# A change to a kernel

A Trainium2 kernel in Tile. Each change is traced through the code before it is run; then its result is given, and at the end why.

## The inputs

From the reference program:

~~~python
D_MODEL = 1024
BATCH = 1
SEQ = 512
DEPTH = 2
GRID_W = 64
CTX_LEN = 256
N_MIXERS = 4
HEAD_DIM = 64
ATTN_SCALE = HEAD_DIM ** -0.5
ROPE_THETA = 10000.0
NORM_EPS = 1e-6
Q_BLOCK = 128
N_MOD = 6
DA_HEADS = D_MODEL // (2 * HEAD_DIM)
NA_HEADS = D_MODEL // HEAD_DIM
NA_ROWS_MAX = 8
NA_COLS = 16
LRU_WIDTH = D_MODEL
LRU_BLOCK = 256
LRU_BLOCKS = LRU_WIDTH // LRU_BLOCK
LRU_CONV = 4
LRU_C = 8.0
GQA_Q_HEADS = D_MODEL // HEAD_DIM
GQA_KV_HEADS = GQA_Q_HEADS // 4
D_FF = 4 * D_MODEL
kernel_name = 'hybrid_interleaved_diffusion_block'
~~~

The reference program's inputs, by name, type and shape:

~~~text
x: float32 [1, 512, 1024]
c: float32 [1, 1024]
ctx: float32 [1, 256, 1024]
c_ctx: float32 [1024]
norm1_g: float32 [2, 1024]
norm2_g: float32 [2, 1024]
w_mod: float32 [2, 1024, 6144]
b_mod: float32 [2, 6144]
w_mlp1: float32 [2, 1024, 4096]
w_mlp2: float32 [2, 4096, 1024]
a_w_qkv: float32 [1, 1024, 3072]
a_q_norm_g: float32 [1, 64]
a_k_norm_g: float32 [1, 64]
a_lambda_q1: float32 [1, 64]
a_lambda_k1: float32 [1, 64]
a_lambda_q2: float32 [1, 64]
a_lambda_k2: float32 [1, 64]
a_subln_g: float32 [1, 128]
a_w_o: float32 [1, 1024, 1024]
b_w_qkv: float32 [1, 1024, 3072]
b_q_norm_g: float32 [1, 64]
b_k_norm_g: float32 [1, 64]
b_rpb: float32 [1, 16, 15, 31]
b_w_o: float32 [1, 1024, 1024]
c_w_in: float32 [0, 1024, 2048]
c_conv_w: float32 [0, 4, 1024]
c_conv_b: float32 [0, 1024]
c_fwd_w_a: float32 [0, 4, 256, 256]
c_fwd_b_a: float32 [0, 1024]
c_fwd_w_x: float32 [0, 4, 256, 256]
c_fwd_b_x: float32 [0, 1024]
c_fwd_lam: float32 [0, 1024]
c_bwd_w_a: float32 [0, 4, 256, 256]
c_bwd_b_a: float32 [0, 1024]
c_bwd_w_x: float32 [0, 4, 256, 256]
c_bwd_b_x: float32 [0, 1024]
c_bwd_lam: float32 [0, 1024]
c_w_o: float32 [0, 1024, 1024]
d_w_qkv: float32 [0, 1024, 1536]
d_q_norm_g: float32 [0, 64]
d_k_norm_g: float32 [0, 64]
d_w_o: float32 [0, 1024, 1024]
~~~

## The kernel

This version passes the check below. Parts that the changes do not touch are left out, as marked.

~~~python
import math
from contextlib import ExitStack, contextmanager
import numpy as np
import concourse.bass as bass
import concourse.tile as tile
from concourse import mybir
from concourse.masks import make_identity
F32 = mybir.dt.float32
F32R = mybir.dt.float32r
AF = mybir.ActivationFunctionType
ALU = mybir.AluOpType
AX = mybir.AxisListType.X
PSUM = bass.MemoryType.PSUM
DRAM = bass.MemoryType.DRAM
P = 128
D = 1024
KT = 8
NCTX = 256
NLAT = 512
T = NCTX + NLAT
NT = T // P
HEADS0 = 8
GROUPS1 = 8
NFF = 32
EPS = 1e-6
LAM_INIT = 0.8 - 0.6 * math.exp(-0.3 * 0)
NEG = -1e30
# ... lines 28 to 38 stand in the diff
PS_ATTN1 = dict(B=2, S=3, A=3)
PS_MLP1 = dict(D0=1, A=2, B=2, D1=1)
PASSES = ((0, 0), (0, 1), (1, 0))
class Block:
    def __init__(self, tc, ctx, a):
        self.tc = tc
        self.nc = tc.nc
        self.a = a
        self.n = 0
        pool = lambda name, bufs, **kw: ctx.enter_context(tc.tile_pool(name=name, bufs=bufs, **kw))
        self.const = pool("const", 1)
        self.wpool = pool("wpool", 5)
# ... lines 51 to 57 stand in the diff
    def pst(self, tag, shape=(P, 512)):
        self.n += 1
        return self.psum[tag].tile(list(shape), F32, tag=tag, name=f"P{tag}{self.n}", bufs=self.pbufs[tag])
    @contextmanager
    def psum_phase(self, name, **banks):
        with ExitStack() as st:
            self.psum, self.pbufs = {}, {}
            for tag, n in banks.items():
                self.psum[tag] = st.enter_context(
                    self.tc.tile_pool(name=name + tag, bufs=n, space=PSUM, reuse_waits="tile"))
                self.pbufs[tag] = n
            yield
# ... lines 70 to 72 left out
    def wload(self, src, n, tile=None, eng=None):
        nc = self.nc
        raw = self.rpool.tile([P, 1024], F32, tag="R", name=self._name("R"))[:, :n]
        nc.sync.dma_start(raw, src)
        w = tile
        if w is None:
            w = self.wpool.tile([P, 2, 1024], F32R, tag="W", name=self._name("W"))
        nc.scalar.activation(w[:, 0, :n], raw, AF.Copy)
        (eng or nc.gpsimd).tensor_sub(w[:, 1, :n], raw, w[:, 0, :n].bitcast(F32))
        return w
    def mod_load(self, l, n, early=False):
        src = self.a["wmod"][l, n]
        if early:
            w = self.wpool.tile([P, 2048], F32, tag="W", name=self._name("W"))
            self.nc.sync.dma_start(w, src)
            ws = [w]
        else:
            ws = [self.rpool.tile([P, 1024], F32, tag="R", name=self._name("R")) for s in range(2)]
            for s in range(2):
                self.nc.sync.dma_start(ws[s], src[:, 1024 * s:1024 * s + 1024])
        return l, n, [w[:, o:o + 256] for w in ws for o in range(0, w.shape[1], 256)]
    def setup(self):
        nc, a, c = self.nc, self.a, self.const
        self.ident = c.tile([P, P], F32, name="ident")
        make_identity(nc, self.ident)
        cv = c.tile([P, KT, 2], F32, name="cv")
        nc.sync.dma_start(cv, a["cv"])
        self.sel = c.tile([P, 32], F32, name="sel")
        nc.scalar.dma_start(self.sel, a["sel"])
        self.bT = c.tile([P, 2, 6, KT], F32, name="bT")
        nc.scalar.dma_start(self.bT, a["bmodT"])
        self.gT = c.tile([P, 2, 2, KT], F32, name="gT")
# ... lines 105 to 110 stand in the diff
        nc.scalar.activation(e, cv, AF.Exp, scale=-1.0)
        nc.vector.tensor_scalar_add(e, e, 1.0)
        r = self.sbt('SA', [P, KT, 2])
        nc.vector.reciprocal(r, e)
        nc.vector.tensor_mul(self.silu[:, :, 0:2], cv, r)
        self.mA = c.tile([P, 2, 2, KT, 2], F32, name="mA")
        self.mB = c.tile([P, 2, 2, KT, 2], F32, name="mB")
        self.gates = self.dram.tile([2, 2, 2, D], F32, name="gates")
    def load_layer0(self):
        nc, a, c = self.nc, self.a, self.const
        g = self.sbt('Y', [P, 4, 64])
        nc.scalar.dma_start(g, a["again"].rearrange("(o r) d -> o r d", o=1).to_broadcast([P, 4, 64]))
        cs = self.sbt('N', [P, 2, 4, 64])
        nc.scalar.dma_start(cs, a["rope"])
        lv = self.sbt('Y', [P, 4, 64])
        nc.scalar.dma_start(lv, a["alam"].rearrange("(o r) d -> o r d", o=1).to_broadcast([P, 4, 64]))
# ... lines 127 to 129 left out
    def setup_layer0(self, g, cs, lv):
        nc, c = self.nc, self.const
        nc.vector.tensor_scalar_mul(g[:, 0:2, :], g[:, 0:2, :], 0.125)
        self.rope = self.sbt('C4', [P, 4, 2, 2, 64])
        for s in range(2):
            for qk in range(2):
                nc.vector.tensor_mul(
                    self.rope[:, :, s, qk, :], cs[:, s, :, :],
                    g[:, 2 * qk + s:2 * qk + s + 1, :].to_broadcast([P, 4, 64]))
        self.cgain = c.tile([P, 2, 64], F32, name="cgain")
        nc.vector.tensor_copy(self.cgain, g[:, 0:4:2, :])
        pr = self.sbt('Y', [P, 2, 64])
        nc.vector.tensor_mul(pr, lv[:, 0:4:2, :], lv[:, 1:4:2, :])
        s2 = self.sbt('SA', [P, 2])
        nc.vector.tensor_reduce(s2, pr, op=ALU.add, axis=AX)
        e2 = self.sbt('SA', [P, 2])
        nc.scalar.activation(e2, s2, AF.Exp)
# ... lines 147 to 150 left out
        self.oT0 = self.dram.tile([HEADS0, P, T], F32, name="oT0")
    def setup_layer1(self):
        nc, a, c = self.nc, self.a, self.const
        bg = self.sbt('SA', [P, 2])
        nc.scalar.dma_start(bg, a["bgain"])
        self.gqk = c.tile([P, 1], F32, name="gqk")
        nc.vector.tensor_scalar(self.gqk, bg[:, 0:1], bg[:, 1:2], 0.125, op0=ALU.mult, op1=ALU.mult)
        self.mask = self.sbt('C4', [P, 3, 256])
        nc.scalar.dma_start(self.mask, a["mask"])
        self.oT1 = self.dram.tile([GROUPS1, P, NLAT], F32, name="oT1")
        self.x2 = self.dram.tile([4, P, D], F32, name="x2")
    def mod_chunk(self, l, n, raws):
        nc = self.nc
        sec, qtr = n // 4, n % 4
        ps = self.pst('A')
        for kt in range(KT):
            q = kt % 4
            nc.tensor.matmul(ps[32 * q:32 * q + 32, 0:256], self.silu[:, kt, :], raws[kt],
                             start=kt < 4, stop=kt >= 4)
        sb = self.sbt('T', [P, 256])
        nc.scalar.activation(sb, ps[:, 0:256], AF.Copy)
        if sec in (2, 5):
            nc.tensor.matmul(ps[0:32, 256:512], self.sel, sb, start=True, stop=True)
            br = self.sbt('T', [2, 256])
            nc.scalar.dma_start(
                br, self.a["bmod"][l, sec:sec + 1, 256 * qtr:256 * qtr + 256].to_broadcast([2, 256]))
# ... lines 177 to 183 left out
        ks = slice(2 * qtr, 2 * qtr + 2)
        bias = self.bT[:, l, sec, ks, None].to_broadcast([P, 2, 2])
        src = ps[:, 256:260].rearrange("p (k s) -> p k s", s=2)
        if sec % 3 == 0:
            nc.vector.tensor_add(self.mB[:, l, norm, ks, :], src, bias)
        else:
            t = self.sbt('SQ', [P, 2, 2])
            nc.vector.tensor_add(t, src, bias)
            nc.vector.scalar_tensor_tensor(
# ... lines 193 to 200 stand in the diff
    def normed(self, halves):
        nc = self.nc
        xn = self.sbt('N', [P, D])
        ss = self.sbt('SA', [P, 2])
        for i, h in enumerate(halves):
            nc.scalar.activation(xn[:, 512 * i:512 * i + 512], h, AF.Square, scale=1.0 / 32.0,
                                 accum_out=ss[:, i:i + 1])
        s1 = self.sbt('SA', [P, 1])
        nc.vector.tensor_add(s1, ss[:, 0:1], ss[:, 1:2])
        r = self.rstd(s1, 1, 'SA')
        for i, h in enumerate(halves):
            nc.vector.tensor_scalar_mul(xn[:, 512 * i:512 * i + 512], h, r[:, 0:1])
        return xn
    def modulated(self, xns, tiles, l, norm, hT, tag):
        nc = self.nc
        s = 1 if tiles[0] < 2 else 0
        n = P * len(tiles)
        cols = slice(P * tiles[0], P * tiles[0] + n)
        per = {'S': 6, 'D': 4, 'S1': 2, 'B1': 2}[tag]
        bank = None
        for kt in range(KT):
            if kt % per == 0:
                bank = self.pst(tag[0], (P, 256 * per))
                for k in range(kt, min(kt + per, KT)):
                    for j, xn in enumerate(xns):
                        o = 256 * (k - kt) + P * j
                        nc.tensor.transpose(bank[:, o:o + P], xn[:, P * k:P * k + P], self.ident)
            ps = bank[:, 256 * (kt % per):]
            f = self.sbt('Y', [P, n])
            nc.scalar.activation(f, ps[:, :n], AF.Identity, bias=self.mB[:, l, norm, kt, s:s + 1],
                                 scale=self.mA[:, l, norm, kt, s:s + 1])
            nc.vector.tensor_copy(hT[kt][:, 0, cols], f)
            nc.vector.tensor_sub(hT[kt][:, 1, cols], f, hT[kt][:, 0, cols].bitcast(F32))
    def normed_early(self, xs):
        nc = self.nc
        tiles = []
        for i in range(NT):
            x = self.sbt('Q', [P, D])
            nc.sync.dma_start(x, xs[i])
            tiles.append(x)
        xnT = [self.sbt('EX'[j % 2], [P, 2, T]) for j in range(4)]
        for i, x in enumerate(tiles):
            junk = self.sbt('N', [P, D])
            ss = self.sbt('SA', [P, 1])
            nc.scalar.activation(junk, x, AF.Square, scale=1.0 / 32.0, accum_out=ss[:, 0:1])
            r = self.rstd(ss, 1, 'SA')
            nc.vector.tensor_scalar_mul(x, x, r[:, 0:1])
            for hf in range(2):
                ps = self.pst('A')
                for j in range(4):
                    nc.tensor.transpose(ps[:, P * j:P * j + P], x[:, P * (4 * hf + j):P * (4 * hf + j) + P], self.ident)
                for u in range(2):
                    dst = xnT[2 * hf + u][:, :, P * i:P * i + P]
                    src = ps[:, 256 * u:256 * u + 256].rearrange("p (k c) -> p k c", k=2)
                    if u == 0:
                        nc.scalar.activation(dst, src, AF.Copy)
                    else:
                        nc.vector.tensor_copy(dst, src)
        return xnT
    def first_head(self, xnT, mods):
        nc = self.nc
        hT, accs = [], {}
        for i in range(NT):
            accs[i] = self.pst(f"Q{i}")
        w = {}
        def modulate_pair(kp):
            for _ in range(2):
                mods.load(True)
            w[kp] = self.wload(self.a["wqa"][0, kp], 768)
            for _ in range(2):
                mods.chunk()
            for kt in (2 * kp, 2 * kp + 1):
                h = self.sbt('H', [P, 2, T], F32R)
                f = xnT[kt // 2][:, kt % 2, :]
                for s, cols in ((0, slice(NCTX, T)), (1, slice(0, NCTX))):
                    nc.vector.tensor_scalar(f[:, cols], f[:, cols], self.mA[:, 0, 0, kt, s:s + 1],
                                            self.mB[:, 0, 0, kt, s:s + 1], op0=ALU.mult, op1=ALU.add)
                    nc.scalar.activation(h[:, 0, cols], f[:, cols], AF.Copy)
                    eng = nc.vector if kt % 2 == 0 else nc.gpsimd
                    eng.tensor_sub(h[:, 1, cols], f[:, cols], h[:, 0, cols].bitcast(F32))
                hT.append(h)
        modulate_pair(0)
        for kp in range(4):
            if kp + 1 < 4:
                modulate_pair(kp + 1)
            for i in range(NT):
                for kt in (2 * kp, 2 * kp + 1):
                    for p, (x, y) in enumerate(PASSES):
                        o = 384 * (kt % 2)
# ... lines 290 to 317 stand in the diff
        lo, hi = slice(0, 64), slice(64, 128)
        for m, (a, b) in enumerate(((lo, hi), (hi, lo))):
            if gain is None:
                nc.scalar.activation(q[a, m, cols], ps[a], AF.Copy)
                nc.vector.tensor_sub(q[b, m, cols], ps[a], q[a, m, cols].bitcast(F32))
            else:
                nc.scalar.activation(q[a, m, cols], ps[a], AF.Copy, scale=gain[a])
                nc.vector.scalar_tensor_tensor(q[b, m, cols], ps[a], gain[a], q[a, m, cols].bitcast(F32),
                                               op0=ALU.mult, op1=ALU.subtract)
    def k_split(self, ps, kh, kl, cols):
        nc = self.nc
        lo, hi = slice(0, 64), slice(64, 128)
        for m, (a, b) in enumerate(((lo, hi), (hi, lo))):
# ... lines 331 to 347 stand in the diff
            eng = nc.vector if accs and i in (2, 4) else nc.gpsimd
            y = ys[i] = xn.rearrange("p (c m) d -> p c m d", m=2)
            if i < 2:
                eng.tensor_mul(y, y, self.cgain[:, :, None, :].to_broadcast([P, 2, 2, 64]))
            else:
                t2 = self.sbt('Y', [P, 2, 2, 64])
                tab = self.rope[:, i - 2]
                sw = y.rearrange("p c m (a b) -> p (c m) a b", b=2)[:, :, :, ::-1]
                for c in range(2):
                    eng.tensor_mul(
                        t2[:, c].rearrange("p m (a b) -> p m a b", b=2), sw[:, 2 * c:2 * c + 2],
                        tab[:, 1, c, None, :].to_broadcast([P, 2, 64]).rearrange("p m (a b) -> p m a b", b=2))
                eng.tensor_mul(y, y, tab[:, 0, :, None, :].to_broadcast([P, 2, 2, 64]))
                eng.tensor_add(y, y, t2)
        def turn(i):
            ps = self.pst('A' if accs else 'C')
            for j in range(2):
                y = ys.pop(i + j)
                for c in range(2):
                    o = 256 * c + P * j
                    nc.tensor.transpose(ps[:, o:o + P], y[:, c].rearrange("p m d -> p (m d)"), self.ident)
# ... lines 369 to 380 stand in the diff
        nc = self.nc
        q, kh, kl, v = qkv
        oT = self.sbt('N', [P, T])
        late = []
        def turn(i, on):
# ... lines 386 to 392 stand in the diff
            ps = self.pst('S', (P, 1536))
            for m in range(2):
                s = ps[:, T * m:T * m + nk]
                for c0, c1 in ((0, 256),) if i < 2 else ((0, 512), (512, 768)) if m == 0 else ((0, 256), (256, 768)):
                    for p, k in enumerate((kh, kl)):
                        nc.tensor.matmul(s[:, c0:c1], q[:, m, P * i:P * i + P], k[:, m, c0:c1],
                                         start=p == 0, stop=p == 1)
            for m in range(2):
                s = ps[:, T * m:T * m + nk]
                mx = self.sbt('SA', [P, 1])
                nc.vector.tensor_reduce(mx, s, op=ALU.max, axis=AX, negate=True)
                nc.scalar.activation(e[:, m, :nk], s, AF.Exp, bias=mx[:, 0:1], accum_out=sm[:, m:m + 1])
            r = self.sbt('SA', [P, 2])
            nc.vector.reciprocal(r, sm)
            cf = self.sbt('SA', [P, 1])
# ... lines 408 to 415 stand in the diff
                for j in range(n):
                    nc.tensor.transpose(ps[:, P * j:P * j + P], e[:, 0, P * (c + j):P * (c + j) + P], self.ident)
# ... lines 418 to 423 stand in the diff
                nc.tensor.matmul(po[:, :256], wT[:, x, P * kt:P * kt + P], v[:, kt].rearrange("p a d -> p (a d)"),
                                 start=(x, kt) == jobs[0], stop=(x, kt) == jobs[-1])
            o = self.sbt('O', [P, P])
            nc.scalar.activation(o, po[:, 128:256], AF.Copy, scale=r[:, 0:1])
            nc.vector.scalar_tensor_tensor(o, po[:, 0:128], r[:, 0:1], o, op0=ALU.mult, op1=ALU.add)
            so = self.sbt('SO', [P, 1])
# ... lines 430 to 439 stand in the diff
            nc.scalar.dma_start(self.oT0[h], oT)
        else:
            last.append(oT)
    def bias1(self, g):
        nc = self.nc
        b = self.sbt('X', [P, 2, 3, 256])
        rpb = self.a["rpb"]
        for m in range(2):
            for j in range(3):
                off = RPB_MARGIN + (2 * g + m) * RPB_HEAD + 16 - WIN_OFF[j] - 31
                nc.sync.dma_start(b[:, m, j, :],
                                  bass.AP(tensor=rpb.tensor, offset=off, ap=[[1, 16], [32, 8], [1, 256]]))
            for j in range(3):
                nc.gpsimd.tensor_add(b[:, m, j], b[:, m, j], self.mask[:, j])
# ... lines 454 to 468 stand in the diff
            nc.vector.tensor_sub(v[:, i, :, 1, :], av, v[:, i, :, 0, :].bitcast(F32))
        def turn(i0):
            ps = self.pst('A')
            for j in range(2):
                f = xs.pop(i0 + j).rearrange("p a d -> p (a d)")
                if i0:
                    nc.tensor.transpose(ps[:, 256 + P * j:256 + P * j + P], f[:, 0:P], self.ident)
                    f = f[:, P:]
                nc.tensor.transpose(ps[:, P * j:P * j + P], f[:, 0:P], self.ident)
# ... lines 478 to 488 stand in the diff
            nc.gpsimd.tensor_copy(vm[64:128, j], v[64:128, 2 + j].bitcast(F32))
        yield
    def attend1(self, g, qkv, last=None):
        nc = self.nc
        q, kh, kl, v, vm = qkv
# ... lines 494 to 556 stand in the diff
            g = self.sbt('N', [P, D])
            self.nc.sync.dma_start(g, self.gates[l, which, s:s + 1, :].to_broadcast([P, D]))
            out[s] = g
        return out
    def project(self, l, wo, oT, last, t0, xsrc, tag_o, tag_h, tag_p, out):
        nc = self.nc
        ntok = T - P * t0
        oHL = []
        def split(st, eng):
            u = self.sbt(tag_o, [P, 2, ntok], F32R)
# ... lines 567 to 578 stand in the diff
            nc.vector.tensor_add(x, src, t)
        w0 = []
        for h in range(KT - 1):
            if h % 2 == 0:
                w0.append(self.wload(wo[0, h // 2], 1024, eng=(nc.vector, nc.gpsimd)[h // 2 % 2]))
# ... lines 584 to 596 stand in the diff
            yield
        split(last[0], nc.vector)
        w1 = [self.wload(wo[1, s], 1024) for s in range(4)]
        nx = 2 * (NT - t0)
        xu = [self.sbt('EX'[j % 2], [P, 3, 512]) for j in range((nx + 2) // 3)]
        xh = {(i, n): xu[(2 * (i - t0) + n) // 3][:, (2 * (i - t0) + n) % 3, :] for i in range(t0, NT) for n in range(2)}
        for i in range(t0, NT):
            ps = self.pst('A')
            part(ps, w0, i, (KT - 1,))
            gated(ps, xh[i, 0], i, 0, x0[(i - t0) // 3][:, (i - t0) % 3, :])
        hT = [self.sbt(tag_h, [P, 2, T], F32R) for _ in range(KT)]
        out.extend((xh, hT))
        for i in range(t0, NT):
            nc.sync.dma_start(xh[i, 1], xsrc(i)[:, 512:1024])
            ps = self.pst('A')
            part(ps, w1, i, range(KT))
            gated(ps, xh[i, 1], i, 1, xh[i, 1])
            if i % 2 == 1:
                xns = [self.normed([xh[j, 0], xh[j, 1]]) for j in (i - 1, i)]
                self.modulated(xns, (i - 1, i), l, 1, hT, tag_p)
    def mlp(self, l, t0, xh, hT, tag, mid, done, side):
        nc = self.nc
        a = self.a
        ntok = T - P * t0
        c0 = P * t0
        halves = ((0, 384, 0), (384, 768, 512)) if t0 == 0 else ((256, 768, 0),)
        nx = 2 * (NT - t0)
        acc = [self.sbt(tag, [P, 3, 512]) for _ in range((nx + 2) // 3)]
        gate = self.load_gates(l, 1, (0, 1) if t0 == 0 else (0,))
        def up(c):
            w = [self.wload(a["w1"][l, c, s], 1024) for s in range(2)]
            hid = []
            for f in range(2):
                ps = self.pst(f'D{f}', (P, 1024))
                cuts = [(o, o + 256, o - c0) for o in range(c0, T, 256)] if c == 0 else halves
                for b0, b1, at in cuts:
                    for kt in range(KT):
                        for p, (x, y) in enumerate(PASSES):
                            o = 256 * (kt % 4) + P * f
                            nc.tensor.matmul(ps[:, at:at + b1 - b0], w[kt // 4][:, x, o:o + P],
                                             hT[kt][:, y, b0:b1],
                                             start=(kt == 0 and p == 0), stop=(kt == KT - 1 and p == 2))
                r = self.sbt('N', [P, ntok])
# ... lines 640 to 646 left out
                nc.scalar.activation(u[:, 0, :], r, AF.Copy)
# ... lines 648 to 650 left out
        def blend():
            for i in range(t0, NT):
                for n in range(2):
                    j = 2 * (i - t0) + n
                    av = acc[j // 3][:, j % 3, :]
                    nc.vector.tensor_mul(av, av, gate[1 if i < 2 else 0][:, 512 * n:512 * n + 512])
                    (nc.gpsimd, nc.vector)[n].tensor_add(xh[i, n], xh[i, n], av)
        def down(cs, hid, end):
            w = [self.wload(a["w2"][l, 2 * c + f], 1024) for c in cs for f in range(2)]
            if end:
                mid()
            for i in range(t0, NT):
                for n in range(2):
                    ps = self.pst('A' if end else 'AB'[n])
                    for f, hd in enumerate(hid):
                        for p, (x, y) in enumerate(PASSES):
                            nc.tensor.matmul(ps, hd[:, x, P * i - c0:P * i - c0 + P], w[f][:, y, 512 * n:512 * n + 512],
                                             start=(f == 0 and p == 0), stop=(f == len(hid) - 1 and p == 2))
                    j = 2 * (i - t0) + n
                    av = acc[j // 3][:, j % 3, :]
                    if end:
                        t = self.sbt('T', [P, 512])
# ... lines 673 to 678 left out
                if end:
                    done(i)
        nc_ = NFF // 2
        hid = up(0)
        for c in range(nc_ - 2):
            nxt = up(c + 1)
# ... lines 685 to 687 left out
            hid = nxt
        hid += up(nc_ - 1)
        blend()
        down((nc_ - 2, nc_ - 1), hid, True)
class Mods:
    def __init__(self, b, todo):
        self.b, self.todo, self.ready = b, todo, []
    def load(self, early=False):
        if self.todo:
            self.ready.append(self.b.mod_load(*self.todo.pop(0), early))
    def chunk(self):
# ... lines 699 to 705 stand in the diff
            mods.chunk()
        elif s.isupper():
            for _ in streams[s.lower()]:
                pass
        else:
            next(streams[s], None)
def hybrid_block(tc, a, out):
    nc = tc.nc
    with ExitStack() as ctx:
        b = Block(tc, ctx, a)
        b.setup()
        xs = a["xin"].rearrange("(t p) d -> t p d", p=P)
        first = [(0, 4 * s + q) for q in range(4) for s in (0, 1)]
        mods = Mods(b, first + [(0, n) for n in range(8, 24)] + [(1, n) for n in range(24)])
        cur, last, done = [], [], []
        with b.psum_phase("ps0", **PS_HEAD0):
            tabs = b.load_layer0()
            xnT = b.normed_early(xs)
            hT, accs = b.first_head(xnT, mods)
            b.setup_layer0(*tabs)
            w = b.load_qkv(a["wqa"], 1)
            for _ in b.qkv0(None, hT, cur, accs):
# ... lines 728 to 741 stand in the diff
            hT1 = [b.sbt('Q', [P, 2, T], F32R) for _ in range(KT)]
            def done0(i):
                if i >= 2:
                    for n in range(2):
                        nc.scalar.dma_start(b.x2[i - 2][:, 512 * n:512 * n + 512], xh[i, n])
                if i % 2 == 1:
                    xx = [b.normed([xh[j, 0], xh[j, 1]]) for j in (i - 1, i)]
# ... lines 749 to 773 stand in the diff
                for n in range(2):
                    nc.scalar.dma_start(out[P * (i - 2):P * (i - 1), 512 * n:512 * n + 512], xh1[i, n])
            b.mlp(1, 2, xh1, hT3, 'Q', lambda: None, done1, lambda: None)
def _c(a):
    return np.ascontiguousarray(a)
def lay_out(i):
    g = {k: np.asarray(v) for k, v in i.items()}
    lat = g["x"].reshape(8, 64, D).transpose(1, 0, 2).reshape(NLAT, D)
# ... lines 782 to 791 left out
    ang = np.concatenate([row[:, None] * inv, col[:, None] * inv], axis=1).astype(np.float32)
    cos, sin = np.cos(ang), np.sin(ang)
    rope = np.stack([np.repeat(cos, 2, axis=1), np.stack([-sin, sin], axis=-1).reshape(NLAT, 64)])
# ... lines 795 to 800 left out
    for j, st in enumerate((np.maximum(qc - 8, 0), qc, np.minimum(qc + 8, 16))):
        mask[:, j] = np.where((kc >= st) & (kc < st + 16), 0.0, NEG).astype(np.float32)[:, None, :]
    return {
        "xin": _c(np.concatenate([g["ctx"][0], lat])),
        "cv": _c(np.stack([g["c"][0], g["c_ctx"]], axis=-1).reshape(KT, P, 2).transpose(1, 0, 2)),
        "sel": sel,
        "bmodT": _c(g["b_mod"].reshape(2, 6, KT, P).transpose(3, 0, 1, 2)),
        "bmod": _c(g["b_mod"].reshape(2, 6, D)),
        "normT": _c(np.stack([g["norm1_g"], g["norm2_g"]]).reshape(2, 2, KT, P).transpose(3, 0, 1, 2)),
        "wmod": _c(g["w_mod"].reshape(2, KT, P, 24, 256).transpose(0, 3, 2, 1, 4).reshape(2, 24, P, 2048)),
# ... lines 811 to 815 left out
        "woa": proj(g["a_w_o"][0]),
        "w1": _c(g["w_mlp1"].reshape(2, 2, 4, P, 16, 256).transpose(0, 4, 1, 3, 2, 5).reshape(2, 16, 2, P, 1024)),
        "w2": _c(g["w_mlp2"].reshape(2, NFF, P, D)),
        "bgain": _c(np.stack([np.tile(g["b_q_norm_g"][0], 2), np.tile(g["b_k_norm_g"][0], 2)], axis=-1)),
        "mask": _c(mask.reshape(P, 3, 256)[:, :, ::-1]),
        "rpb": rpb,
        "wqb": heads(g["b_w_qkv"][0]),
        "wob": proj(g["b_w_o"][0]),
# ... lines 824 to 838 left out
~~~

## The check

Each version is built for the chip and then run in the instruction-level simulator with its race detector on. The run must end, and the outputs must be finite and agree with the reference within bounds. A version can fail by a data race, a semaphore race, a deadlock, NaN or inf, wrong values, a read of memory that it has not written, or a refusal by the build. The simulator fills memory that was never written with NaN and refuses most reads of bytes that still belong to an earlier tile. Tile gives a tile its slot at its first write; tiles of one tag take their slots in the order in which the code first writes them, while other ready work may be reordered; a deadlock over slots is found when the kernel is built.

## Change 1, to the kernel above

~~~diff
--- before.py
+++ after.py
@@ -28,11 +28,16 @@
 RPB_MARGIN = 32
 RPB_HEAD = 15 * 32
 WIN_OFF = (0, -8, -16)
-ORD_FIRST = "aa"
-ORD_HEAD = "qlalmqmaqqaqbqqbqaAQ"
-ORD_OUT0 = "lmlmaqaqaqAQ"
-ORD_GROUP = "qaqqaqaqaqAQ"
-ORD_OUT1 = "aqaqaqaAQ"
+ORD_HEAD = "aa qq aa q p q l a q a q m l a qq a q aaa q m aaa qq a q b a q aa"
+ORD_OUT0 = "q l aaaa p a m l a m a q a q aaa q aaa qq a q a qq aa Q"
+ORD_FIRST1 = "qqqqqqqqqqqq rr q a"
+ORD_GROUP = "qq a q a qq a a q a q a aa qqq a a r q a r b"
+ORD_GROUP7 = "qq a q a qq a a q a q a aa l qqq a a m q a b"
+ORD_OUT1 = "q a l a m a l aa m a q aa q a q a qq a l m Q"
+MODS_LATE = 4
+ATT0 = ((0, 1), (1, 0), (2, 0), (1, 1), (2, 1), (0, 2), (0, 3), (1, 2), (2, 2), (0, 4), (1, 3), (2, 3),
+        (0, 5), (1, 4), (2, 4), (1, 5), (2, 5))
+ATT1 = ((0, 1), (1, 0), (2, 0), (0, 2), (1, 1), (2, 1), (0, 3), (1, 2), (2, 2), (1, 3), (2, 3))
 PS_HEAD0 = dict(A=2, Q2=1, Q0=1, Q1=1, Q3=1, Q4=1, Q5=1)
 PS_ATTN0 = dict(C=1, B=2, A=2, S=1)
 PS_MLP0 = dict(D0=1, D1=1, A=2, B=2)
@@ -51,7 +56,7 @@
         self.rpool = pool("rpool", 2)
         self.sb = pool("sb", 1)
         self.dram = pool("dram", 1, space=DRAM)
-    BUFS = {"H": 8, "Q": 8, "E": 2, "X": 2, "N": 4, "Y": 7, "O": 4, "T": 2, "SQ": 12, "SA": 12, "SO": 8, "V": 1, "C4": 1}
+    BUFS = {"H": 8, "Q": 8, "E": 2, "X": 2, "N": 4, "Y": 6, "O": 4, "T": 2, "SQ": 12, "SA": 12, "SO": 8, "V": 1, "C4": 1}
     def sbt(self, tag, shape, dt=F32):
         self.n += 1
         return self.sb.tile(shape, dt, tag=tag, name=f"{tag}{self.n}", bufs=self.BUFS[tag])
@@ -105,6 +110,10 @@
         nc.scalar.dma_start(self.gT, a["normT"])
         self.half = c.tile([P, 32], F32, name="half")
         nc.vector.memset(self.half, -0.5)
+        self.one = c.tile([P, 1], F32, name="one")
+        nc.vector.memset(self.one, 1.0)
+        self.sq = c.tile([P, 4, 65], F32, name="sq")
+        nc.vector.memset(self.sq, EPS)
         self.silu = c.tile([P, KT, 32], F32, name="silu")
         nc.vector.memset(self.silu, 0.0)
         e = self.sbt('SA', [P, KT, 2])
@@ -193,8 +202,10 @@
                 self.mA[:, l, norm, ks, :], t, 1.0, self.gT[:, norm, l, ks, None].to_broadcast([P, 2, 2]),
                 op0=ALU.add, op1=ALU.mult)
     def rstd(self, ss, n, tag):
-        nc = self.nc
-        nc.vector.tensor_scalar_add(ss, ss, EPS)
+        self.nc.vector.tensor_scalar_add(ss, ss, EPS)
+        return self.power(ss, n, tag)
+    def power(self, ss, n, tag):
+        nc = self.nc
         r = self.sbt(tag, [P, n])
         nc.gpsimd.tensor_tensor(r, ss, self.half[:, :n], op=ALU.pow)
         return r
@@ -290,28 +301,25 @@
                         nc.tensor.matmul(accs[i][:, :384], hT[kt][:, x, P * i:P * i + P], w[kp][:, y, o:o + 384],
                                          start=(kt == 0 and p == 0), stop=(kt == KT - 1 and p == 2))
         return hT, accs
-    def qkv_matmul(self, w, hT, i, c0, n):
-        nc = self.nc
-        acc = self.pst('A')
-        for kt in range(KT):
+    def qkv_matmul(self, acc, half, w, hT, i, c0, n):
+        nc = self.nc
+        for kt in range(4 * half, 4 * half + 4):
             for p, (x, y) in enumerate(PASSES):
                 o = 384 * (kt % 2) + c0
                 nc.tensor.matmul(acc[:, :n], hT[kt][:, x, P * i:P * i + P], w[kt // 2][:, y, o:o + n],
                                  start=(kt == 0 and p == 0), stop=(kt == KT - 1 and p == 2))
-        return acc
     def qk_normed(self, acc, ns):
         nc = self.nc
         n = 64 * ns
         raw = self.sbt('Y', [P, n])
         nc.scalar.activation(raw, acc[:, :n], AF.Copy)
-        sq = self.sbt('Y', [P, n])
-        nc.scalar.activation(sq, raw, AF.Square, scale=0.125)
+        xn = raw.rearrange("p (a b) -> p a b", b=64)
+        nc.scalar.activation(self.sq[:, :ns, 0:64], xn, AF.Square, scale=0.125)
         ss = self.sbt('SQ', [P, ns])
-        nc.vector.tensor_reduce(ss, sq.rearrange("p (a b) -> p a b", b=64), op=ALU.add, axis=AX)
-        r = self.rstd(ss, ns, 'SQ')
-        xn = raw.rearrange("p (a b) -> p a b", b=64)
-        nc.vector.tensor_mul(xn, xn,
-                             r[:, :, None].to_broadcast([P, ns, 64]))
+        nc.vector.tensor_reduce(ss, self.sq[:, :ns], op=ALU.add, axis=AX)
+        r = self.power(ss, ns, 'SQ')
+        nc.vector.scalar_tensor_tensor(xn, xn, 1.0, r[:, :, None].to_broadcast([P, ns, 64]),
+                                       op0=ALU.mult, op1=ALU.mult)
         return xn
     def q_split(self, ps, q, cols, gain=None):
         nc = self.nc
@@ -331,17 +339,16 @@
             nc.scalar.activation(kh[a, m, cols], ps[a], AF.Copy)
             nc.vector.tensor_sub(kl[a, m, cols], ps[a], kh[a, m, cols].bitcast(F32))
             nc.scalar.activation(kh[b, m, cols], ps[a], AF.Copy)
-            nc.vector.tensor_copy(kl[b, m, cols], kl[a, m, cols].bitcast(F32))
+            nc.gpsimd.tensor_copy(kl[b, m, cols], kl[a, m, cols].bitcast(F32))
     def load_qkv(self, w, g):
         return [self.wload(w[g, s], 768) for s in range(4)]
     def qkv0(self, w, hT, out, accs=None, tag='Q'):
         nc = self.nc
+        v = self.sbt(tag, [P, NT, 2, P], F32R)
         q, kh, kl = (self.sbt(tag, [P, 2, T], F32R) for _ in range(3))
-        v = self.sbt(tag, [P, NT, 2, P], F32R)
         out.extend((q, kh, kl, v))
         ys = {}
-        def tile_(i):
-            acc = accs[i] if accs else self.qkv_matmul(w, hT, i, 0, 384)
+        def tile_(i, acc):
             xn = self.qk_normed(acc, 4)
             nc.scalar.activation(v[:, i, 0, :], acc[:, 256:384], AF.Copy)
             nc.vector.tensor_sub(v[:, i, 1, :], acc[:, 256:384], v[:, i, 0, :].bitcast(F32))
@@ -369,12 +376,22 @@
             cols = slice(P * i, P * i + 256)
             self.q_split(ps[:, 0:256], q, cols)
             self.k_split(ps[:, 256:512], kh, kl, cols)
-        for i, t in ((0, None), (1, None), (2, 0), (3, None), (4, 2), (5, None)):
-            tile_(i)
-            yield
-            if t is not None:
-                turn(t)
+        if accs:
+            for i, t in ((0, None), (1, None), (2, 0), (3, None), (4, 2), (5, 4)):
+                tile_(i, accs[i])
+                if t is not None:
+                    turn(t)
+            return
+        for i in range(NT):
+            acc = self.pst('A')
+            for half in range(2):
+                self.qkv_matmul(acc, half, w, hT, i, 0, 384)
+                if half == 1:
+                    tile_(i, acc)
                 yield
+                if (i, half) in ((3, 0), (4, 1)):
+                    turn(0 if i == 3 else 2)
+                    yield
         turn(4)
         yield
     def attend0(self, h, qkv, last=None):
@@ -386,7 +403,7 @@
             pt = self.pst('B')
             nc.tensor.transpose(pt[:, :P], on, self.ident)
             nc.scalar.activation(oT[:, P * i:P * i + P], pt[:, :P], AF.Copy, scale=self.subg[:, 0:1])
-        for i in range(NT):
+        def scores(i):
             nk = NCTX if i < 2 else T
             e = self.sbt('E', [P, 2, T])
             sm = self.sbt('SA', [P, 2])
@@ -408,8 +425,11 @@
             nc.vector.tensor_scalar(cf, r[:, 1:2], sm[:, 0:1], self.neglam[:, 0:1], op0=ALU.mult, op1=ALU.mult)
             nc.vector.scalar_tensor_tensor(e[:, 0, :nk], e[:, 1, :nk], cf[:, 0:1], e[:, 0, :nk],
                                            op0=ALU.mult, op1=ALU.add)
-            wT = self.sbt('X', [P, 2, T], F32R)
-            nkt = nk // P
+            soft[i] = e, r
+        def turned(i):
+            nkt = 2 if i < 2 else NT
+            e = soft[i][0]
+            wT = wTs[i] = self.sbt('X', [P, 2, T], F32R)
             for c in range(0, nkt, 3):
                 ps = self.pst('B')
                 n = min(3, nkt - c)
@@ -418,6 +438,9 @@
                 cc = slice(P * c, P * (c + n))
                 nc.scalar.activation(wT[:, 0, cc], ps[:, :P * n], AF.Copy)
                 nc.vector.tensor_sub(wT[:, 1, cc], ps[:, :P * n], wT[:, 0, cc].bitcast(F32))
+        def weigh(i):
+            nkt = 2 if i < 2 else NT
+            wT, r = wTs.pop(i), soft.pop(i)[1]
             po = self.pst('B')
             jobs = [(x, kt) for c in range(0, nkt, 3) for x in range(2) for kt in range(c, min(c + 3, nkt))]
             for x, kt in jobs:
@@ -430,10 +453,16 @@
             on = self.sbt('O', [P, P])
             nc.scalar.activation(on, o, AF.Square, scale=1.0 / math.sqrt(128.0), accum_out=so[:, 0:1])
             ro = self.rstd(so, 1, 'SO')
-            nc.vector.tensor_scalar_mul(on, o, ro[:, 0:1])
+            nc.vector.scalar_tensor_tensor(on, o, ro[:, 0:1], self.one[:, 0:1].to_broadcast([P, P]),
+                                           op0=ALU.mult, op1=ALU.mult)
             late.append((i, on))
             if len(late) > 1:
                 turn(*late.pop(0))
+        soft, wTs = {}, {}
+        scores(0)
+        yield
+        for stage, i in ATT0:
+            (scores, turned, weigh)[stage](i)
             yield
         turn(*late.pop(0))
         if last is None:
@@ -454,15 +483,13 @@
         return b
     def qkv1(self, w, hT, out, tag='H'):
         nc = self.nc
+        v = self.sbt(tag, [P, NT, 2, 2, 64], F32R)
         q = self.sbt(tag, [P, 2, NLAT], F32R)
         kh, kl = (self.sbt(tag, [P, 2, T], F32R) for _ in range(2))
-        v = self.sbt(tag, [P, NT, 2, 2, 64], F32R)
         vm = self.sbt('V', [P, 2, 2, 2, 64], F32R)
         out.extend((q, kh, kl, v, vm))
         xs = {}
-        def tile_(i):
-            c0 = 128 if i < 2 else 0
-            acc = self.qkv_matmul(w, hT, i, c0, 384 - c0)
+        def tile_(i, acc, c0):
             xs[i] = self.qk_normed(acc, 2 if i < 2 else 4)
             av = acc[:, 256 - c0:384 - c0].rearrange("p (m d) -> p m d", m=2)
             nc.scalar.activation(v[:, i, :, 0, :], av, AF.Copy)
@@ -478,11 +505,18 @@
             if i0:
                 self.q_split(ps[:, 256:512], q, slice(P * i0 - 256, P * i0), gain=self.gqk)
             self.k_split(ps[:, :256], kh, kl, slice(P * i0, P * i0 + 256))
-        for i, t in ((0, None), (1, None), (2, 0), (3, None), (4, 2), (5, None)):
-            tile_(i)
-            yield
-            if t is not None:
-                turn(t)
+        for i in range(NT):
+            acc = self.pst('A')
+            c0 = 128 if i < 2 else 0
+            for half in range(2):
+                self.qkv_matmul(acc, half, w, hT, i, c0, 384 - c0)
+                if half == 1:
+                    tile_(i, acc, c0)
+                if half == 1 or i > 1:
+                    yield
+                if (i, half) in ((3, 0), (4, 1)):
+                    turn(0 if i == 3 else 2)
+                    yield
         turn(4)
         for j in range(2):
             nc.gpsimd.tensor_copy(vm[0:64, j], v[0:64, 4 + j].bitcast(F32))
@@ -494,63 +528,77 @@
         oT = self.sbt('T', [P, NLAT])
         starts = (0, 64, 192, 256)
         bias = self.bias1(g)
-        for jp in range(2):
-            for m in range(2):
-                e = self.sbt('E', [P, 2, 576])
-                sm = self.sbt('SA', [P, 2])
-                for jj in range(2):
-                    j = 2 * jp + jj
-                    s = self.pst('S')
-                    for c0, src in ((0, 0), (256, 256 + starts[j])):
-                        for p, k in enumerate((kh, kl)):
-                            nc.tensor.matmul(s[:, c0:c0 + 256], q[:, m, P * j:P * j + P],
-                                             k[:, m, src:src + 256], start=p == 0, stop=p == 1)
-                    win = s[:, 256:512].rearrange("p (c r) -> p r c", r=8)
-                    nc.vector.tensor_add(win, win, bias[:, m, j if j < 2 else j - 1].rearrange(
-                        "p (r c) -> p r c", r=8)[:, ::-1, ::-1])
-                    mx = self.sbt('SA', [P, 1])
-                    nc.vector.tensor_reduce(mx, s, op=ALU.max, axis=AX, negate=True)
-                    nc.scalar.activation(e[:, jj, 0:512], s, AF.Exp, bias=mx[:, 0:1], accum_out=sm[:, jj:jj + 1])
-                r = self.sbt('SA', [P, 2])
-                nc.vector.reciprocal(r, sm)
-                for jj in range(2):
-                    nc.vector.tensor_scalar_mul(e[:, jj, 0:512], e[:, jj, 0:512], r[:, jj:jj + 1])
-                jm = 1 - jp
-                nc.vector.tensor_copy(e[:, jm, 512:576], e[:, jm, 256:320])
-                blocks = [(0, 0), (1, 0), (0, 128), (1, 128)]
-                if jp == 0:
-                    blocks += [(0, 384), (1, 320), (0, 256), (1, 448)]
-                    tiles = [3, 2]
-                else:
-                    blocks += [(0, 320), (1, 256), (1, 384), (0, 448)]
-                    tiles = [4, 5]
-                pT = [self.sbt('N', [P, 2, 512], F32R) for _ in range(2)]
-                for hb in range(2):
-                    ps = self.pst('B')
-                    for b in range(4):
-                        jj, c = blocks[4 * hb + b]
-                        nc.tensor.transpose(ps[:, P * b:P * b + P], e[:, jj, c:c + P], self.ident)
-                    nc.scalar.activation(pT[hb][:, 0, :], ps, AF.Copy)
-                    nc.vector.tensor_sub(pT[hb][:, 1, :], ps, pT[hb][:, 0, :].bitcast(F32))
-                one, mixc = (0, 1) if jp == 0 else (1, 0)
-                jobs = [(v[:, 0, m], 0, 0, 256, 0), (v[:, 1, m], 0, 256, 256, 0),
-                        (v[:, tiles[0], m], 1, 0, 256, 0),
-                        (v[:, tiles[1], m], 1, 256, 128, 128 * one), (vm[:, jp, m], 1, 384, 128, 128 * mixc)]
-                po = self.pst('B')
-                for n_, (vt, hb, src, n, dst) in enumerate(jobs):
-                    for x in range(2):
-                        nc.tensor.matmul(po[:, dst:dst + n], vt.rearrange("p a d -> p (a d)"),
-                                         pT[hb][:, x, src:src + n],
-                                         start=(n_ == 0 and x == 0), stop=(n_ == 4 and x == 1))
-                a, b = ((slice(0, 64), slice(64, 128)) if m == 0 else (slice(64, 128), slice(0, 64)))
-                cols = slice(256 * jp, 256 * jp + 256)
-                nc.scalar.activation(oT[a, cols], po[b, :256], AF.Copy)
-                nc.vector.tensor_add(oT[a, cols], po[a, :256], oT[a, cols])
+        units = [(jp, m) for jp in range(2) for m in range(2)]
+        soft, pTs = {}, {}
+        def scores(u):
+            jp, m = units[u]
+            e = soft[u] = self.sbt('E', [P, 2, 576])
+            sm = self.sbt('SA', [P, 2])
+            for jj in range(2):
+                j = 2 * jp + jj
+                s = self.pst('S')
+                for c0, src in ((0, 0), (256, 256 + starts[j])):
+                    for p, k in enumerate((kh, kl)):
+                        nc.tensor.matmul(s[:, c0:c0 + 256], q[:, m, P * j:P * j + P],
+                                         k[:, m, src:src + 256], start=p == 0, stop=p == 1)
+                win = s[:, 256:512].rearrange("p (c r) -> p r c", r=8)
+                nc.vector.tensor_add(win, win, bias[:, m, j if j < 2 else j - 1].rearrange(
+                    "p (r c) -> p r c", r=8)[:, ::-1, ::-1])
+                mx = self.sbt('SA', [P, 1])
+                nc.vector.tensor_reduce(mx, s, op=ALU.max, axis=AX, negate=True)
+                nc.scalar.activation(e[:, jj, 0:512], s, AF.Exp, bias=mx[:, 0:1], accum_out=sm[:, jj:jj + 1])
+            r = self.sbt('SA', [P, 2])
+            nc.vector.reciprocal(r, sm)
+            for jj in range(2):
+                nc.vector.tensor_scalar_mul(e[:, jj, 0:512], e[:, jj, 0:512], r[:, jj:jj + 1])
+            jm = 1 - jp
+            nc.vector.scalar_tensor_tensor(e[:, jm, 512:576], e[:, jm, 256:320], 1.0,
+                                           self.one[:, 0:1].to_broadcast([P, 64]), op0=ALU.mult, op1=ALU.mult)
+        def turned(u):
+            jp, m = units[u]
+            e = soft.pop(u)
+            blocks = [(0, 0), (1, 0), (0, 128), (1, 128)]
+            if jp == 0:
+                blocks += [(0, 384), (1, 320), (0, 256), (1, 448)]
+            else:
+                blocks += [(0, 320), (1, 256), (1, 384), (0, 448)]
+            pT = pTs[u] = [self.sbt('N', [P, 2, 512], F32R) for _ in range(2)]
+            for hb in range(2):
+                ps = self.pst('B')
+                for b in range(4):
+                    jj, c = blocks[4 * hb + b]
+                    nc.tensor.transpose(ps[:, P * b:P * b + P], e[:, jj, c:c + P], self.ident)
+                nc.scalar.activation(pT[hb][:, 0, :], ps, AF.Copy)
+                nc.vector.tensor_sub(pT[hb][:, 1, :], ps, pT[hb][:, 0, :].bitcast(F32))
+        def weigh(u):
+            jp, m = units[u]
+            pT = pTs.pop(u)
+            tiles = [3, 2] if jp == 0 else [4, 5]
+            one, mixc = (0, 1) if jp == 0 else (1, 0)
+            jobs = [(v[:, 0, m], 0, 0, 256, 0), (v[:, 1, m], 0, 256, 256, 0),
+                    (v[:, tiles[0], m], 1, 0, 256, 0),
+                    (v[:, tiles[1], m], 1, 256, 128, 128 * one), (vm[:, jp, m], 1, 384, 128, 128 * mixc)]
+            po = self.pst('B')
+            for n_, (vt, hb, src, n, dst) in enumerate(jobs):
+                for x in range(2):
+                    nc.tensor.matmul(po[:, dst:dst + n], vt.rearrange("p a d -> p (a d)"),
+                                     pT[hb][:, x, src:src + n],
+                                     start=(n_ == 0 and x == 0), stop=(n_ == 4 and x == 1))
+            a, b = ((slice(0, 64), slice(64, 128)) if m == 0 else (slice(64, 128), slice(0, 64)))
+            cols = slice(256 * jp, 256 * jp + 256)
+            nc.scalar.activation(oT[a, cols], po[b, :256], AF.Copy)
+            nc.vector.tensor_add(oT[a, cols], po[a, :256], oT[a, cols])
+        scores(0)
+        yield
+        for stage, u in ATT1:
+            (scores, turned, weigh)[stage](u)
+            if (stage, u) != ATT1[-1]:
                 yield
         if last is None:
             nc.scalar.dma_start(self.oT1[g], oT)
         else:
             last.append(oT)
+        yield
     def load_gates(self, l, which, types):
         out = {}
         for s in types:
@@ -567,12 +615,13 @@
             nc.scalar.activation(u[:, 0, :], st, AF.Copy)
             eng.tensor_sub(u[:, 1, :], st, u[:, 0, :].bitcast(F32))
             oHL.append(u)
-        def part(ps, w, i, hs):
+        def part(ps, w, i, hs, end=KT - 1):
             c = P * (i - t0)
+            first = 0 if hs[0] else hs[0]
             for h in hs:
                 for p, (x, y) in enumerate(PASSES):
                     nc.tensor.matmul(ps, oHL[h][:, x, c:c + P], w[h // 2][:, y, 512 * (h % 2):512 * (h % 2) + 512],
-                                     start=(h == hs[0] and p == 0), stop=(h == hs[-1] and p == 2))
+                                     start=(h == first and p == 0), stop=(h == end and p == 2))
         def gated(ps, x, i, n, src):
             t = self.sbt('T', [P, 512])
             nc.vector.tensor_mul(t, ps, gate[1 if i < 2 else 0][:, 512 * n:512 * n + 512])
@@ -584,13 +633,16 @@
             st = self.sbt('N', [P, ntok])
             nc.sync.dma_start(st, oT[h])
             split(st, nc.vector if h % 3 == 0 and h else nc.gpsimd)
+        yield
         gate = self.load_gates(l, 0, (0, 1) if t0 == 0 else (0,))
         x0 = [self.sbt(tag_h, [P, 3, 512], F32) for _ in range((NT - t0 + 2) // 3)]
         for i in range(t0, NT):
             x = x0[(i - t0) // 3][:, (i - t0) % 3, :]
             nc.sync.dma_start(x, xsrc(i)[:, 0:512])
             ps = self.pst('A')
-            part(ps, w0, i, range(KT - 1))
+            part(ps, w0, i, range(4), KT - 2)
+            yield
+            part(ps, w0, i, range(4, KT - 1), KT - 2)
             gated(ps, x, i, 0, x)
             yield
         while not last:
@@ -699,7 +751,7 @@
         if self.ready:
             self.b.mod_chunk(*self.ready.pop(0))
 def run(mods, order, **streams):
-    for s in order:
+    for s in order.replace(" ", ""):
         if s == "l":
             mods.load()
         elif s == "m":
@@ -728,14 +780,15 @@
                 pass
         with b.psum_phase("psA", **PS_ATTN0):
             att = b.attend0(0, cur)
-            run(mods, ORD_FIRST, a=att)
+            run(mods, "a", a=att)
+            ahead = iter(())
             for h in range(1, HEADS0):
                 nxt = []
                 qkv = b.qkv0(w if h == 1 else b.load_qkv(a["wqa"], h), hT, nxt)
                 att2 = b.attend0(h, nxt, last if h + 1 == HEADS0 else None)
-                run(mods, ORD_HEAD, q=qkv, a=att, b=att2)
-                att = att2
-            run(mods, ORD_OUT0, a=att, q=b.project(0, a["woa"], b.oT0, last, 0, lambda i: xs[i], 'H', 'Q', 'S', done))
+                run(mods, ORD_HEAD, q=qkv, a=att, b=att2, p=ahead)
+                att, ahead = att2, qkv
+            run(mods, ORD_OUT0, a=att, p=ahead, q=b.project(0, a["woa"], b.oT0, last, 0, lambda i: xs[i], 'H', 'Q', 'S', done))
             xh, hT2 = done
         with b.psum_phase("psB", **PS_MLP0):
             b.setup_layer1()
@@ -749,25 +802,28 @@
                     b.modulated(xx, (i - 1, i), 1, 0, hT1, 'B1')
             w1 = []
             def sideB():
-                mods.load(True)
-                mods.chunk()
+                if len(mods.todo) > MODS_LATE:
+                    mods.load(True)
+                    mods.chunk()
             def mid0():
                 for s in range(4):
                     t = b.sbt('H', [P, 2, T], F32R)
                     w1.append(b.wload(a["wqb"][0, s], 768, t))
             b.mlp(0, 0, xh, hT2, 'H', mid0, done0, sideB)
         with b.psum_phase("psC", **PS_ATTN1):
+            cur, nxt, last = [], [], []
+            qkv, att = b.qkv1(w1, hT1, cur), b.attend1(0, cur)
+            nqkv = b.qkv1(b.load_qkv(a["wqb"], 1), hT1, nxt)
+            run(mods, ORD_FIRST1, q=qkv, r=nqkv, a=att)
+            for g in range(1, GROUPS1):
+                att2 = b.attend1(g, nxt, last if g + 1 == GROUPS1 else None)
+                qkv, nqkv, nxt = nqkv, None, []
+                if g + 1 < GROUPS1:
+                    nqkv = b.qkv1(b.load_qkv(a["wqb"], g + 1), hT1, nxt)
+                run(mods, ORD_GROUP if nqkv else ORD_GROUP7, q=qkv, r=nqkv, a=att, b=att2)
+                att = att2
             cur = []
-            run(mods, "Q", q=b.qkv1(w1, hT1, cur))
-            for g in range(GROUPS1):
-                nxt, last = [], [] if g + 1 == GROUPS1 else None
-                att = b.attend1(g, cur, last)
-                if last is None:
-                    w = b.load_qkv(a["wqb"], g + 1)
-                    run(mods, ORD_GROUP, a=att, q=b.qkv1(w, hT1, nxt))
-                else:
-                    run(mods, ORD_OUT1, a=att, q=b.project(1, a["wob"], b.oT1, last, 2, lambda i: b.x2[i - 2], 'Q', 'H', 'S1', nxt))
-                cur = nxt
+            run(mods, ORD_OUT1, a=att, q=b.project(1, a["wob"], b.oT1, last, 2, lambda i: b.x2[i - 2], 'Q', 'H', 'S1', cur))
             xh1, hT3 = cur
         with b.psum_phase("psD", **PS_MLP1):
             def done1(i):
~~~

### Trace

1. Diff in order.
- Constants: new order strings, `MODS_LATE`, `ATT0`, `ATT1`.
- `BUFS`: tag Y goes from 7 to 6.
- `setup`: const tiles `one` [P,1] and `sq` [P,4,65], filled with 1.0 and EPS.
- `rstd` is split, with `power` as the second half.
- `qkv_matmul` takes `acc` and `half`. `qk_normed` squares into `self.sq`.
- `k_split`: one copy moves to gpsimd.
- `qkv0`/`qkv1`: v is created first, and tiles are issued in halves.
- `attend0`/`attend1`: split into `scores`, `turned`, `weigh` (tags E, X, N; PSUM S, B).
- `project`: `part` gains `end` and `first`; the seven-head sum is issued in two parts.
- `run` strips spaces; the main loops get `ahead`, `r` and `nqkv`.

2. Does `self.sq` give the right sum? Columns 0:64 receive (0.125x)^2 and column 64 keeps EPS from the memset. The reduce over 65 columns therefore gives mean square plus EPS, and `power` applies the -0.5. With ns=2 the slice `[:, :2]` is used. The buffer is one const tile, so Tile orders the next Square after the reduce. Space: one Y slot of 256 fp32 is 1024 B, against 1040+4 B added before padding; growth is tens of bytes.

3. Are six Y slots enough? In `qkv0` the raws of tiles 0, 1 and 2 live until `turn(0)` at (3,0), before tile 3 is normed. Then 2, 3 and 4 live until `turn(2)` at (4,1). That is three raws plus short-lived `t2`. With `ahead`, raws 4 and 5 wait for `p`, which comes after three q steps (one new raw). Six slots cover it.

4. Is anything in head 0..7 read before it is issued? `qkv0` yields 12 half steps, two turns and a last one: 15. `ORD_HEAD` has 14 q, and `p` in the next order runs `turn(4)`. Steps of `attend0`: `scores(0)`, 17 stages, then the tail. Before `b`, 15 a steps have run beyond `scores(0)`, through `ATT0[14]`. After `b` come three more, finishing the generator. In the next order four a steps precede `p`, reaching `ATT0[3]`; `scores(2)`, the first to need all keys, is `ATT0[5]`. The order holds. `cur`/`nxt` are filled at the first q, long before the attention body unpacks them.

5. Slots in `attend0`: E=2. `scores(2)` follows `turned(0)` and `scores(3)` follows `turned(1)`; at `b` only e of tile 5 is live, so `scores(0)` of the next head has a slot. X=2: at most two `wT` are open. Q=8 holds two heads' four tiles, and the older head ends before the next `qkv0` starts writing. This closes on the counts.

6. Layer 1. `qkv1` yields 2 + 8 + 2 + 1 = 13. `ORD_FIRST1` gives 13 q for group 0. Its first 12 consume all uses of `w1` (H tiles), so the `v` of group 1 at `rr` can take a freed H slot. `ORD_GROUP` has 11 q after two r: 13 again. Its 11 a plus one `b` make 12, and `attend1` yields 1+10+1. The r steps come after all scores of the old group, so its q and k slots free for the new v.

7. V has one buffer, and the `vm` copies of group g stand in code before `weigh(3)` of g-1. Could they lock? `weigh(3)` needs only pT, v and the old vm, none of which depend on the new vm; the copies simply wait for its release. No cycle is visible. The four W tiles of the next group similarly wait only on matmuls that can proceed.

8. New operands: `kl` on gpsimd is SBUF to SBUF, with no PSUM operand. The `scalar_tensor_tensor` calls read SBUF broadcasts, and `one` is written in `setup`. Legal.

9. Modulation chunks: `sideB` leaves four in `todo`; `ORD_GROUP7` has one `l` and `ORD_OUT1` three, each followed by an `m`. The count matches.

10. Now `part`: `first = 0 if hs[0] else hs[0]`. If `hs[0]` is nonzero, first is 0; if it is zero, first is `hs[0]`, also 0. So `first` is always 0. Three kinds of call:
- `range(4)` with end 6: start at h=0, p=0; no stop yet.
- `range(4, 7)` with end 6: no start, stop at h=6. This continues the same `ps`, as intended.
- `range(KT)` with w1: start at 0, stop at 7. Correct.

11. A fourth call remains: `part(ps, w0, i, (KT - 1,))`, after `ps = self.pst('A')`. Here h is only 7. `start=(h == first and p == 0)` is `7 == 0`, False on all three passes. Previously `hs[0]` was 7 and pass 0 started the group. Now a fresh tile gets three matmuls with no start.

12. What is in that bank? Tag A has two banks in psA. Before this loop they held the seven-head sums, 512 columns wide, opened by a start at h=0. That sets the written bits over all 512 columns and partitions. By the Trainium skill's PSUM page, a matmul without `first_mm` adds where the bit is set, and nothing but a TensorE instruction changes the bits. So head 7's product is added to an old partial sum for another token tile. `gated` then multiplies it by the gate, adds it to the `x0` slice and writes the sum to `xh[i, 0]`, for every i from t0 to 5, in both layers.

13. Could it be refused instead of computed? The bytes were written by the earlier tile in that slot, and the access is a matmul write that accumulates inside PSUM, not an engine read. A simulator that counted it as a read of the earlier tile would give a stale-read refusal; one that follows the bits adds the old finite sum. The values are finite, so NaN is not expected.

14. Weighing: steps 2 to 9 close; no lock or build refusal was found. The missing start in step 11 is certain on every schedule, and the residual's first 512 columns are wrong by a whole stale attention projection. The forecast is wrong values, with a stale-data refusal as the next possibility.

Verdict before the run: it gives wrong values (chance of passing: 4 in 100).

### Result

The version read memory that it had not written, or went out of bounds.

~~~text
RuntimeError: Attempt to read data for psum tensor PA1317_6151 (id: 339) accessed memory that's potentially conflicting with
  - PA1300_6073 (line 65, 
~~~

## Trying a fix

Step 11 found it; step 13 foresaw this refusal. PA1317 fits head 7's first `ps` in layer 0, two tag-A tiles after PA1300, the tile-4 seven-head sum. The conflict list is cut. Only calls with `end` below `KT - 1` may fix `first` at 0.

~~~diff
--- before.py
+++ after.py
@@ -618,5 +618,5 @@
         def part(ps, w, i, hs, end=KT - 1):
             c = P * (i - t0)
-            first = 0 if hs[0] else hs[0]
+            first = 0 if end < KT - 1 else hs[0]
             for h in hs:
                 for p, (x, y) in enumerate(PASSES):
~~~

The head-7 call keeps `end` at 7, so `first` becomes 7 and pass 0 opens its group. Both seven-head calls pass 6 and keep `first` at 0, and the `range(KT)` call still starts at 0. Nothing is allocated or reordered. The remaining risk is a fault hidden behind this one, in the layer-1 interleaving, which the stopped run likely never reached; the counts there look sound. Chance of passing: 77 in 100.

The patched version passed the check.

The passed check confirms that head 7's group needed its own start, and it found no second fault behind it; no chip ran the patched version. The patch cures the fault and gives up nothing: the seven-head sum stays split. No other `part` call needs mending. The try's match of PA1317 and PA1300 to tiles assumes that `_name`, which is left out, counts one per name.

## Why change 1 failed

The rule is that the first matmul into each bank and quadrant of a fresh PSUM tile should have a start, since the slot's written bits outlive the earlier tile. Before the change, `start=(h == hs[0] and p == 0)` opened a group in every call, head 7's included.

A chip would be harmed (not run): the Trainium skill's PSUM page says that a matmul without `first_mm` accumulates where the bit is set, so the projection would be wrong with no error.

The trace in hindsight. Steps 13 and 14 chose the wrong symptom. Step 13 called the access "a matmul write that accumulates inside PSUM, not an engine read" and step 14 put wrong values first, though step 12 had just shown old bytes entering the sum. The stated check refuses a read of bytes that still belong to an earlier tile, and the simulator follows the PSUM written bits. Together those turn an add onto a set bit into a refused read, and the run stops before any output is compared.

Step 12 also stretched layer 0 to both layers. `PS_ATTN1` gives A three banks, and `ORD_OUT1` ends with `l m Q`, so a `mod_chunk` tile is among the last A tiles there. Not every bank last held a 512-column seven-head sum, so step 12 did not show the same stale addend for every tile of layer 1. Step 14's "a whole stale attention projection" overstates it too: the sum left in tile 4's bank covered seven of the eight heads.

To carry over. When an accumulation is split over several calls, evaluate the start condition for every caller, including those the split did not target. Where a fresh PSUM tile's first write is a matmul that lacks start and an earlier tile left the written bits of its slot set, expect this simulator to refuse the read of the earlier tile's bytes before any value is compared.
